# A change to a kernel

A Trainium2 kernel in raw Bass. Each change is traced through the code before it is run; then its result is given, and at the end why.

## The inputs

From the reference program:

~~~python
D_MODEL = 1024
BATCH = 1
SEQ = 1024
DEPTH = 2
DEC_BATCH = 8
DEC_SEQ = 8
PAST_LEN = 1024
PAGE_SIZE = 128
N_EVEN = (DEPTH + 1) // 2
N_ODD = DEPTH // 2
H_A = 8
DH_A = 64
FOX_W = H_A * DH_A
Q_BLOCK = 128
H_B = 8
DH_B = 64
RW_W = H_B * DH_B
R_W = 64
R_A = 64
R_V = 32
R_G = 128
RW_GN_EPS = 64e-5
H_C = 8
DK_C = 128
DV_C = 128
GDN_K = H_C * DK_C
GDN_V = H_C * DV_C
GDN_QKV = 2 * GDN_K + GDN_V
CONV_C = 4
GDN_CHUNK = 64
D_FF = 2816
CONV_F = 3
EPS = 1e-6
FOX_COLS = 4 * FOX_W + H_A
RW_COLS = 3 * RW_W + R_W + R_A + R_G
EV_IN = FOX_COLS + RW_COLS
EV_MIX = FOX_W + RW_W
OD_IN = GDN_QKV + GDN_V + 2 * H_C
kernel_name = 'fox_rwkv7_gdn_convffn_hybrid_step'
F32 = jnp.float32
~~~

The reference program's inputs, by name, type and shape:

~~~text
x_prompt: float32 [1, 1024, 1024]
x_sample: float32 [8, 8, 1024]
cache_fox_k: float32 [1, 80, 128, 8, 64]
cache_fox_v: float32 [1, 80, 128, 8, 64]
cache_fox_logf: float32 [1, 80, 128, 8]
state_rwkv: float32 [1, 8, 8, 64, 64]
state_rwkv_shift: float32 [1, 8, 1792]
state_gdn: float32 [1, 8, 8, 128, 128]
state_gdn_conv: float32 [1, 8, 3, 3072]
state_ffn_conv: float32 [2, 8, 2, 5632]
page_table: int32 [8, 8]
norm_mix: float32 [2, 1024]
norm_ffn: float32 [2, 1024]
norm_out: float32 [1024]
ev_w_in: float32 [1, 1024, 3848]
ev_w_out: float32 [1, 1024, 1024]
fox_b_f: float32 [1, 8]
fox_q_gain: float32 [1, 64]
fox_k_gain: float32 [1, 64]
rw_mu: float32 [1, 1792]
rw_w0: float32 [1, 512]
rw_w2: float32 [1, 64, 512]
rw_a0: float32 [1, 512]
rw_a2: float32 [1, 64, 512]
rw_g2: float32 [1, 128, 512]
rw_k_k: float32 [1, 512]
rw_k_a: float32 [1, 512]
rw_r_k: float32 [1, 8, 64]
rw_ln_w: float32 [1, 512]
rw_ln_b: float32 [1, 512]
rw_v0: float32 [0, 512]
rw_v1: float32 [0, 512, 32]
rw_v2: float32 [0, 32, 512]
od_w_in: float32 [1, 1024, 4112]
od_w_out: float32 [1, 1024, 1024]
gdn_conv_w: float32 [1, 4, 3072]
gdn_A_log: float32 [1, 8]
gdn_dt_bias: float32 [1, 8]
gdn_norm_w: float32 [1, 128]
ffn_w_up: float32 [2, 1024, 5632]
ffn_conv_w: float32 [2, 3, 5632]
ffn_conv_b: float32 [2, 5632]
ffn_w_down: float32 [2, 2816, 1024]
~~~

## The kernel

This version passes the check below. Parts that the changes do not touch are left out, as marked.

~~~python
from contextlib import ExitStack
import concourse.bass as bass
from concourse import mybir
F32 = mybir.dt.float32
F32R = mybir.dt.float32r
I32 = mybir.dt.int32
ACT = mybir.ActivationFunctionType
ALU = mybir.AluOpType
AX = mybir.AxisListType
P = 128
D = 1024
KD = D // P
# ... lines 13 to 16 left out
NT = SEQ // P
GROUPS = [(0, 364), (364, 364), (728, 360)]
GW = 364
H, DH = 8, 64
FOX_W = H * DH
FOX_COLS = 4 * FOX_W + H
RW_W = H * DH
R_W, R_A, R_G = 64, 64, 128
RW_COLS = 3 * RW_W + R_W + R_A + R_G
# ... lines 26 to 29 left out
DK = 128
# ... lines 31 to 35 left out
EPS = 1e-6
# ... lines 37 to 50 left out
    def sb(self, name, shape, dt=F32):
        return self.ctx.enter_context(self.nc.sbuf_tensor(f"{self.name}_{name}", shape, dt))
# ... lines 53 to 73 left out
def bc(ap, axis, n):
    shape = list(ap.shape)
    new = ap.unsqueeze(axis)
    shape.insert(axis, n)
    return new.to_broadcast(shape)
# ... lines 79 to 132 left out
def store_y(nc, C, xT, gain, y):
    with Phase(nc, "sty") as ph:
        pt = ph.ps("pt", [P, 2, KD, P])
        rows_sb = ph.sb("rows", [P, 2, D])
        junk = ph.sb("junk", [P, D])
# ... lines 138 to 163 left out
        def _(act):
            for i in range(N):
# ... lines 166 to 169 left out
                act.activation(junk[:rows, :], pt[:rows, i % 2].rearrange("p k t -> p (k t)"), ACT.Square,
                               accum_out=ss[:rows, i:i + 1]).then_inc(squared, 1)
# ... lines 172 to 181 left out
                pool.tensor_tensor(rstd[:rows, i:i + 1], ms[:rows, i:i + 1], C["half"][:rows, 0:1],
                                   ALU.pow).then_inc(rooted, 1)
# ... lines 184 to 194 left out
def norm(nc, C, name, xT, gain, xh, xl, conv=None):
# ... lines 196 to 204 left out
        (g_in, filled, squared_a, squared_d, summed, meaned, rooted, diagonal, spreads, normed, high, low) = (
            ph.sem(n) for n in ("g_in", "filled", "squared_a", "squared_d", "summed", "meaned", "rooted",
                                "diagonal", "spreads", "normed", "high", "low"))
# ... lines 208 to 249 left out
            pool.tensor_tensor(rstd[:], ms[:], C["half"][:, :N], ALU.pow).then_inc(rooted, 1)
# ... lines 251 to 276 left out
def project_rows(nc, name, xh, xl, w, cw, n, dst):
    with Phase(nc, name) as ph:
        loops, ragged = divmod(n, 2)
        NBUF, NACC = 2, 3
# ... lines 281 to 286 left out
        high, low, summed, evicted, pace = (ph.sem(s) for s in ("high", "low", "summed", "evicted", "pace"))
# ... lines 288 to 338 left out
        def evict(eng, c, t):
# ... lines 340 to 342 left out
            dst_, src = o[:rows, t % NACC, :], acc[t % NACC][:rows, :cw]
# ... lines 344 to 362 left out
def project_back(nc, name, srcs, mh, ml, w, xT):
    with Phase(nc, name) as ph:
# ... lines 365 to 370 left out
        high, low, summed, added, pace = (ph.sem(n) for n in ("high", "low", "summed", "added", "pace"))
# ... lines 372 to 434 left out
    rows, taps = NB * T1, T1 + 1
# ... lines 436 to 466 left out
    rows = T1 * (1 + NB)
# ... lines 468 to 492 left out
def conv_up(nc, C, name, xh, xl, w, taps, cw_sb, prev, tail, dst=None, wd=None, xT=None):
# ... lines 494 to 699 left out
def fox_prep(nc, C, p, q_gain, k_gain, b_f, qkA, sog, qTs, kTs, lfs, fk, fv, flf):
    A = DH + 2
    N = NT + 1
    with Phase(nc, "fxp") as ph:
# ... lines 704 to 746 left out
        def _(pool):
# ... lines 748 to 751 left out
            for i in range(N):
                r = rows_of(i)
                pool.wait_ge(meaned, i + 1)
                pool.tensor_tensor(rstd[:r], ms[:r], C["half"][:r, :2 * H], ALU.pow).then_inc(rooted, 1)
# ... lines 756 to 761 left out
        def _(act):
# ... lines 763 to 780 left out
            for i in range(N):
# ... lines 782 to 785 left out
                act.activation(sq[:r, i % 2], pf[:r, i % 2], ACT.Square).then_inc(squared, 1)
# ... lines 787 to 818 left out
        def _(dve):
# ... lines 820 to 840 left out
            for i in range(N):
# ... lines 842 to 844 left out
                dve.tensor_scalar(ms[:r], ss[:r], 1.0 / DH, EPS, ALU.mult, ALU.add).then_inc(meaned, 1)
# ... lines 846 to 856 left out
def fox_prompt(nc, C, qkA, sog, fv, mixT):
    A = DH + 2
    U = 2 * NT
    with Phase(nc, "fx") as ph:
# ... lines 861 to 869 left out
        S = [ph.ps(f"S{b}", [P, 2, 512]) for b in range(2)]
# ... lines 871 to 873 left out
        (v_in, masked, staged, scored, maxed, expd, turned, copied, valued, rinv, gated, o_turned, mixed) = (
            ph.sem(s) for s in ("v_in", "masked", "staged", "scored", "maxed", "expd", "turned", "copied",
                                "valued", "rinv", "gated", "o_turned", "mixed"))
# ... lines 877 to 888 left out
        def _(pe):
# ... lines 890 to 916 left out
            def body(i):
# ... lines 918 to 931 left out
                for half in range(2):
                    pe.wait_ge(mixed, i * 2 + (half + 1))
# ... lines 934 to 940 left out
        def _(act):
            act.sem_inc(expd, 2)
            act.sem_inc(mixed, 1)
            def exp(i, u):
                L = (u % NT + 1) * P
                act.wait_ge(maxed, i * U + (u + 1))
                act.activation(pr[:, u % 2, :L], S[u % 2].rearrange("p a b -> p (a b)")[:, :L], ACT.Exp,
                               bias=mx[:, u:u + 1], accum_out=rs[:, u:u + 1]).then_inc(expd, 1)
            def body(i):
# ... lines 950 to 957 left out
                for half in range(2):
                    act.wait_ge(o_turned, i * 2 + (half + 3))
                    act.copy(mixT[:, bass.ds(i, 1), half * 512:(half + 1) * 512].rearrange("p o t -> p (o t)"),
                             psM.rearrange("p a b -> p (a b)")).then_inc(mixed, 1)
# ... lines 962 to 965 left out
        def _(dve):
# ... lines 967 to 990 left out
            def finish(i, u):
# ... lines 992 to 994 left out
                dve.reciprocal(ri[:, b:b + 1], rs[:, b:b + 1]).then_inc(rinv, 1)
# ... lines 996 to 1004 left out
def fox_sample(nc, C, qTs, kTs, lfs, sog, fv, pool_k, pool_v, pool_lf, page_table, mixT):
    HQ = H * TS
    NK = PAST + TS
    with Phase(nc, "fs") as ph:
# ... lines 1009 to 1035 left out
        S = ph.ps("S", [P, 1024])
# ... lines 1037 to 1046 left out
        dve_step, pace = ph.sem("dve_step"), ph.sem("pace")
# ... lines 1048 to 1135 left out
        def _(act):
            act.wait_ge(gate_turned, 1)
            act.copy(sgT[:], psK[0][:, :, :NS]).then_inc(k_copied, 2)
            def body(i, b, j):
# ... lines 1140 to 1144 left out
                act.activation(pr[:], st[:], ACT.Exp, bias=mx[:], accum_out=rs[:]).then_inc(expd, 1)
# ... lines 1146 to 1151 left out
        def _(dve):
# ... lines 1153 to 1200 left out
            dve.wait_ge(dve_step, NB * step.per)
            dve.tensor_tensor(mixT[:, 0:4, SEQ:], red[:], sgT[:], ALU.mult)
GROUP = 4
def inverse_buffers(ph, T):
    return {n: [ph.sb(f"{n}{g}", [T, GROUP, T]) for g in range(2)] for n in ("NL", "X", "XT", "PX")}
def inverse_sems(ph):
    return {n: ph.sem(n) for n in ("n_level", "p_done", "p_copied", "x_done", "x_added")}
# ... lines 1208 to 1212 left out
def inverse_pool(pool, C, I, s, NT_, T, levels, i):
    for l in range(levels):
        for g in range(2):
            n = 2 * l + g
            if l:
                pool.wait_ge(s["p_done"], i * (2 * levels) + (n - 1))
            if l == 1:
                pool.wait_ge(s["x_added"], i * (2 * levels) + (n - 1))
            pool.tensor_tensor(I["NL"][g][:], NT_[:, g * GROUP:(g + 1) * GROUP, :],
                               bc(C["join"][:T, l, :T], 1, GROUP), ALU.mult).then_inc(s["n_level"], 1)
def inverse_pe(pe, C, I, s, PS, T, levels, i, between):
# ... lines 1224 to 1232 left out
    for l in range(levels):
        for g in range(2):
# ... lines 1235 to 1240 left out
            heads(PS[:, bank], I["NL"][g], lambda h: ident if l == 0 else I["X"][g][:, h, :])\
                .then_inc(s["p_done"], 1)
# ... lines 1243 to 1252 left out
def inverse_act(act, I, s, PS, T, levels, i):
    for l in range(1, levels):
        for g in range(2):
            n = 2 * l + g
            act.wait_ge(s["p_done"], i * (2 * levels) + (n + 1))
            act.copy(I["PX"][g][:], PS[:T, 3 * g, :].rearrange("p (h t) -> p h t", h=GROUP)[:, :, :T])\
                .then_inc(s["p_copied"], 1)
def inverse_dve(dve, C, I, s, PS, T, levels, i, between=None):
# ... lines 1261 to 1263 left out
    for l in range(levels):
        for g in range(2):
            n = 2 * l + g
            X, XT = I["X"][g], I["XT"][g]
            if l == 0:
                dve.wait_ge(s["p_done"], i * (2 * levels) + (n + 1))
# ... lines 1270 to 1296 left out
                step(pool.tensor_tensor(C["join"][:, l, :], blocks[:, l + 1, :], blocks[:, l, :], ALU.subtract))
# ... lines 1298 to 1303 left out
def rwkv(nc, C, sample, R, prw, state_in, shift_in, W, mixT, state_out, shift_out):
# ... lines 1305 to 1310 left out
    with Phase(nc, "rs" if sample else "rw") as ph:
# ... lines 1312 to 1315 left out
        rk = prv[:, 0:RW_W] if sample else ph.sb("rk", [T, RW_W])
# ... lines 1317 to 1327 left out
        at, rt = e0, e1
# ... lines 1329 to 1335 left out
        S = ph.sb("S", [P, NSEQ, PR, P])
# ... lines 1337 to 1342 left out
        I = inverse_buffers(ph, T)
        PS = ph.ps("PS", [P, 8, 512])
# ... lines 1345 to 1350 left out
        dve_step, pool_step, pace, dve_pace = (ph.sem(n) for n in ("dve_step", "pool_step", "pace", "dve_pace"))
# ... lines 1352 to 1401 left out
        def _(pool):
# ... lines 1403 to 1431 left out
            def body(i, last):
                step.turn(i)
                pool.wait_ge(s["squared"], i + 1)
                pool.tensor_tensor(r8[:], m8[:], C["half"][:T, :H], ALU.pow).then_inc(s["kk_rooted"], 1)
                pool.wait_ge(s["tilded"], i + 1)
                step(pool.tensor_tensor(rk[:], cur[:, 0:RW_W], kf[:], ALU.mult))
                pool.tensor_tensor(rk[:], rk[:], par["r_k"][:], ALU.mult).then_inc(s["rk_done"], 1)
# ... lines 1439 to 1448 left out
                pool.tensor_tensor(r8[:], m8[:], C["half"][:T, :H], ALU.pow).then_inc(s["y_rooted"], 1)
# ... lines 1450 to 1455 left out
        def _(act):
# ... lines 1457 to 1467 left out
            def body(i):
# ... lines 1469 to 1493 left out
                act.copy(u0[:], PS[:T, 6, :]).then_inc(s["u0_done"], 1)
# ... lines 1495 to 1498 left out
                act.activation(sq[:], y[:], ACT.Square).then_inc(s["y_squared"], 1)
# ... lines 1500 to 1506 left out
        def _(pe):
# ... lines 1508 to 1518 left out
            def body(i):
# ... lines 1520 to 1584 left out
                pe.wait_ge(s["u0_done"], i + 1)
# ... lines 1586 to 1624 left out
        def _(dve):
# ... lines 1626 to 1629 left out
            def body(i):
# ... lines 1631 to 1633 left out
                low = slice(3 * RW_W, RW_COLS)
                dve.tensor_tensor(cur[:, low], prv[:, low], raw[:, low], ALU.add).then_inc(s["low_shifted"], 1)
# ... lines 1636 to 1676 left out
                for n in range(4):
# ... lines 1678 to 1680 left out
                    src = PS[:T, 4 * gr + 2 * t:4 * gr + 2 * t + 2, :].rearrange("p q (m x) -> p q m x", m=2)
                    dst = (LB, LK)[t][:, gr * GROUP:(gr + 1) * GROUP].rearrange("p (m q) a t -> p q m (a t)", q=2)
                    keep = bc(bc(mask.rearrange("p a t -> p (a t)"), 1, 2), 1, 2)
                    dve.copy_predicated(dst, keep.bitcast(I32), src[:, :, :, :2 * T]).then_inc(s["masked"], 1)
# ... lines 1685 to 1697 left out
                else:
                    seg = bc(cols[:], 2, P)
                    for m in range(PR):
# ... lines 1701 to 1706 left out
                        for q in range(2):
                            rows = slice(q * DH, (q + 1) * DH)
                            src = PS[:, 0:2, :].rearrange("p a (b c) -> p (a b) c", c=P)
# ... lines 1710 to 1725 left out
def gdn_gates(nc, C, zba, A_log, dt_bias, beta, gate, K, rowg):
    with Phase(nc, "gg") as ph:
# ... lines 1728 to 1736 left out
        step_sem, zeroed, blocked = ph.sem("step"), ph.sem("zeroed"), ph.sem("blocked")
# ... lines 1738 to 1784 left out
        def _(dve):
# ... lines 1786 to 1791 left out
            step(dve.reciprocal(beta[:], eb[:]))
            dve.tensor_scalar(K["nbeta"][:], beta[:, 0:NT, :], -1.0, None, ALU.mult)
# ... lines 1794 to 1798 left out
            dve.tensor_scalar(K["nG"].rearrange("p n h -> p (n h)"), ps[:, 0:n], -1.0, None, ALU.mult)\
# ... lines 1800 to 1805 left out
BASE = 16
NBLK = P // BASE
ROWS = NBLK * H
TOP = 3
def gdn_prompt(nc, C, K, qkv, zba, rowg, scr, norm_w, mixT, state_out):
    HF = GROUP
    HB = P // 2
    blocks_d, x_d, xt_d = scr
    with Phase(nc, "gd") as ph:
        qk = [ph.sb(f"qk{b}", [P, 2 * H, P]) for b in range(4)]
        v = ph.sb("v", [P, H, P])
# ... lines 1817 to 1841 stand in the diff
        ident = C["ident"]
        slots = range(-2, NT + 2)
        def has(i):
            return 0 <= i < NT
        def heads(ap):
            return ap.rearrange("p (h t) -> p h t", h=HF)
        def half(g):
            return slice(g * HF, (g + 1) * HF)
# ... lines 1850 to 1852 left out
        def _(sp):
# ... lines 1854 to 1863 left out
            def load_row(i):
                if i:
                    sp.wait_ge(s["la_done"], 4 * i)
                sp.dma_start(E.rearrange("p h t -> p (h t)"),
# ... lines 1868 to 1873 left out
            def gather_blocks(i):
                sp.wait_ge(s["la_done"], 4 * i + 4)
                if i:
                    sp.wait_ge(s["sub_in"], 16 * i)
                for b in range(NBLK):
                    r = slice(b * BASE, (b + 1) * BASE)
                    sp.dma_start(blocks_d[b].rearrange("h r j -> r h j"), LAK[i % 2][r, :, r])\
                        .then_inc(s["blocks_out"], 16)
                sp.wait_ge(s["blocks_out"], 16 * NBLK * (i + 1))
                if i:
                    sp.wait_ge(s["sub_done"], i)
                sp.dma_start(subN[:], blocks_d.rearrange("b h r j -> (b h) r j")).then_inc(s["sub_in"], 16)
            def scatter_blocks(i):
                sp.wait_ge(s["sub_done"], i + 1)
                if i:
                    sp.wait_ge(s["xct_in"], 16 * NBLK * i)
                    sp.wait_ge(s["xc_in"], 16 * NBLK * i)
                sp.dma_start(xt_d.rearrange("b h c r -> (b h) c r"), subXT[:]).then_inc(s["x_out"], 16)
                sp.dma_start(x_d.rearrange("b h r c -> (b h) r c"), subX[:]).then_inc(s["x_out"], 16)
                sp.wait_ge(s["x_out"], 32 * (i + 1))
                if i:
                    sp.wait_ge(s["xt_set"], 2 * i)
                    sp.wait_ge(s["x_set"], 2 * i)
                for b in range(NBLK):
                    r = slice(b * BASE, (b + 1) * BASE)
                    sp.dma_start(XcT[r], xt_d[b].rearrange("h c r -> c h r")).then_inc(s["xct_in"], 16)
                for b in range(NBLK):
                    r = slice(b * BASE, (b + 1) * BASE)
                    sp.dma_start(Xc[r], x_d[b].rearrange("h r c -> r h c")).then_inc(s["xc_in"], 16)
# ... lines 1903 to 1909 left out
            for t in slots:
# ... lines 1911 to 1918 left out
                if has(t + 3) and t >= 0:
                    load_qk(t + 3)
                if has(t + 1) and t >= 0:
# ... lines 1922 to 1926 left out
        def _(pe):
            def rows(i, part):
                for g in range(2):
                    if part == "k":
                        pe.wait_ge(qk_in[i % 4], 16 * (i // 4 + 1))
                        pe.wait_ge(s["la_done"], 4 * min(i + 1, NT - 1) + 3 + g)
                    elif part == "q":
                        pe.wait_ge(s["ke_out"], 2 * i + g + 1)
                    else:
                        pe.wait_ge(s["v_in"], 16 * (i + 1))
                        pe.wait_ge(s["q_sq"], 2 * i + g + 1)
                    for h in range(HF):
                        f = g * HF + h
                        src = v[:, f, :] if part == "v" else qk[i % 4][:, f + (H if part == "k" else 0), :]
                        mm = pe.transpose(PS[:, 4 + g, h * P:(h + 1) * P], src, ident[:])
                    mm.then_inc(s[part + "_rows"], 1)
            def grams(i, uses):
                pair = qk[i % 4].rearrange("p (a h) t -> p h a t", a=2)
                for u in uses:
                    if u == 0:
                        pe.wait_ge(qk_in[i % 4], 16 * (i // 4 + 1))
                    if u >= 2:
                        pe.wait_ge(s["la_done"], 4 * i + u - 1)
                    elif i >= 2:
                        pe.wait_ge(s["vb_out"], 2 * (i - 2) + u + 1)
                    elif i:
                        pe.wait_ge(s["la_done"], 4 * (i - 1) + 3 + u)
                    for n in range(2):
                        h = 2 * u + n
                        mm = pe.matmul(PS[:, 4 + u % 2, n * 256:(n + 1) * 256], qk[i % 4][:, H + h, :], pair[:, h],
                                       start=True, stop=True)
                    mm.then_inc(s["gram"], 1)
            def product(i, q):
                for g in range(2):
# ... lines 1961 to 1967 stand in the diff
                        pe.wait_ge(s["xt_set"], 2 * i + g + 1)
                    if 2 * TOP * i + 2 * q:
                        pe.wait_ge(s["px_done"], 2 * TOP * i + 2 * (q - 1) + g + 1)
                    for h in range(HF):
                        x = xt(i, g)[:, h * P:(h + 1) * P]
# ... lines 1973 to 1979 stand in the diff
                l = 4 + q
                for g in range(2):
                    pe.wait_ge(s["px_done"], 2 * TOP * i + 2 * q + g + 1)
                    if q == 0:
                        pe.wait_ge(s["x_set"], 2 * i + g + 1)
                        if i:
                            pe.wait_ge(s["x_added"], 2 * TOP * (i - 1) + 2 * (TOP - 1) + g + 1)
                    for h in range(HF):
                        o = PS[:, 2 + g, h * P:(h + 1) * P]
                        x = XX[:, 0, g, h * P:(h + 1) * P]
                        if q < 2:
                            pe.matmul(half_columns(o, l, 0, P), PX[g][:, h, :], half_columns(x, l, 0, P), start=True,
                                      stop=True)
                            mm = pe.matmul(half_columns(o, l, 1, P), x, half_columns(PX[g][:, h, :], l, 1, P),
                                           start=True, stop=True)
                        else:
                            mm = pe.matmul(PS[:HB, 2 + g, h * HB:(h + 1) * HB], x[:HB, :HB], PX[g][:HB, h, :HB],
                                           start=True, stop=True)
                    mm.then_inc(s["x_sum"], 1)
            def state_product(i, part):
# ... lines 2000 to 2011 stand in the diff
                    mm.then_inc(s[part + "_sum"], 1)
            def solve(i):
                for g in range(2):
                    pe.wait_ge(s["qs_out"], 2 * i + g + 1)
                    pe.wait_ge(s["u0_done"], 2 * i + g + 1)
                    pe.wait_ge(s["x_added"], 2 * TOP * i + 2 * (TOP - 1) + g + 1)
                    for h in range(HF):
                        mm = pe.matmul(PS[:, 6 + g, h * P:(h + 1) * P], xt(i, g)[:, h * P:(h + 1) * P],
                                       vb[i % 2][:, g * HF + h, :], start=True, stop=True)
                    mm.then_inc(s["w_sum"], 1)
            def outputs(i):
                for g in range(2):
# ... lines 2024 to 2030 stand in the diff
                for g in range(2):
                    pe.wait_ge(s["o_out"], 2 * i + g + 1)
                    for h in range(g * HF, (g + 1) * HF):
                        mm = pe.matmul(PS[:, 6 + g, h % HF * P:(h % HF + 1) * P], ke[i % 2][:, h, :], w[:, h, :],
                                       start=True, stop=True)
                    mm.then_inc(s["s_sum"], 1)
            def turn_y(i):
# ... lines 2038 to 2043 stand in the diff
            for t in slots:
# ... lines 2045 to 2077 stand in the diff
        def _(act):
            def decay(i):
                act.wait_ge(s["row_in"], 16 * (i + 1))
                for h in range(H):
                    ins = act.activation(E[:, h, :], E[:, h, :], ACT.Abs, bias=K["nG"][:, i, h:h + 1])
                ins.then_inc(s["absd"], 1)
                act.wait_ge(s["absd"], i + 1)
                act.activation(E[:], E[:], ACT.Exp, scale=-1.0).then_inc(s["e_done"], 1)
            def squares_q(i):
                for g in range(2):
# ... lines 2088 to 2090 left out
                    elif i >= 2:
                        act.wait_ge(s["y_sq"], 2 * (i - 2) + 2)
                    elif i:
                        act.wait_ge(s["q_sq"], 2 * i)
# ... lines 2095 to 2101 stand in the diff
                    act.wait_ge(s["o_out"], 2 * i + g + 1)
                    if g:
                        act.wait_ge(s["y_sq"], 2 * i + 1)
                    else:
                        act.wait_ge(s["q_sq"], 2 * min(i + 1, NT - 1) + 2)
                        if i:
# ... lines 2108 to 2114 stand in the diff
                    act.wait_ge(s["k_rows"], 2 * i + g + 1)
                    if i >= 2:
                        act.wait_ge(s["s_sum"], 2 * (i - 2) + g + 1)
                    for h in range(HF):
                        f = g * HF + h
                        ins = act.activation(ke[i % 2][:, f, :], PS[:, 4 + g, h * P:(h + 1) * P], ACT.Copy,
                                             scale=K["eg"][:, 1, i, f:f + 1])
                    ins.then_inc(s["ke_out"], 1)
            def copy_product(i, q):
                for g in range(2):
                    act.wait_ge(s["p_done"], 2 * TOP * i + 2 * q + g + 1)
                    if q < 2:
                        ins = act.copy(PX[g][:], heads(PS[:, g, :]))
                    else:
                        ins = act.copy(PX[g][:HB, :, :HB],
                                       PS[:HB, g, :HF * HB].rearrange("p (h t) -> p h t", h=HF))
                    ins.then_inc(s["px_done"], 1)
            def out_qs(i):
                for g in range(2):
                    act.wait_ge(s["qs_sum"], 2 * i + g + 1)
                    if i:
                        act.wait_ge(s["y_turned"], 2 * (i - 1) + g + 1)
                    for h in range(HF):
                        f = g * HF + h
                        ins = act.activation(y[:, f, :], PS[:, 6 + g, h * P:(h + 1) * P], ACT.Copy,
                                             scale=K["eg"][:, 0, i, f:f + 1])
                    ins.then_inc(s["qs_out"], 1)
# ... lines 2142 to 2150 left out
            def store_y(i):
                if i == 0:
                    act.wait_ge(s["par_in"], 16)
                for g in range(2):
                    act.wait_ge(s["y_turned"], 2 * i + g + 1)
                    act.activation(mixT[:, half(g), i * P:(i + 1) * P], heads(PS[:, 6 + g, :]), ACT.Copy,
                                   scale=gain[:, 0:1]).then_inc(s["mixed"], 1)
            for t in slots:
# ... lines 2159 to 2175 stand in the diff
                    copy_product(t, 2)
                if old:
                    gate_z(t - 1)
                    square_y(t - 1)
        @block.gpsimd
        def _(pool):
            pool.memset(subX[:], 0.0).then_inc(s["zeroed"], 1)
            pool.wait_ge(s["zeroed"], 1)
            pool.memset(subX.rearrange("p r c -> p (r c)")[:, 0:BASE * BASE:BASE + 1], 1.0).then_inc(s["zeroed"], 1)
            pool.memset(S[:], 0.0).then_inc(s["zeroed"], 1)
            def level(i, q):
                for g in range(2):
                    pool.wait_ge(s["la_done"], 4 * i + 2 * g + 2)
                    if i:
# ... lines 2190 to 2208 stand in the diff
                for g in range(2):
                    if side:
                        pool.wait_ge(s["xct_in"], 16 * NBLK * (i + 1))
                        if i >= 2:
                            pool.wait_ge(s["w_sum"], 2 * (i - 2) + g + 1)
                        src, dst, done = XcT, xt(i, g), s["xt_set"]
                    else:
                        pool.wait_ge(s["xc_in"], 16 * NBLK * (i + 1))
                        if i:
                            pool.wait_ge(s["x_sum"], 2 * TOP * (i - 1) + 2 * (TOP - 1) + g + 1)
                        src, dst, done = Xc, XX[:, 0, g], s["x_set"]
                    pool.tensor_tensor(dst.rearrange("p (h b c) -> p h b c", h=HF, c=BASE), bc(src[:, half(g), :], 2, NBLK),
                                       bc(keep, 1, HF), ALU.mult).then_inc(done, 1)
            def scale_state(i):
                pool.wait_ge(s["qs_sum"], 2 * i + 2)
                if i:
                    pool.wait_ge(s["s_added"], 2 * i)
# ... lines 2226 to 2235 stand in the diff
                if old:
                    scale_state(t - 1)
                if nxt:
# ... lines 2239 to 2247 stand in the diff
            def substitute(i, first, last):
                if first == 1:
                    dve.wait_ge(s["zeroed"], 2)
                    dve.wait_ge(s["sub_in"], 16 * (i + 1))
                    if i:
                        dve.wait_ge(s["x_out"], 32 * i)
                for r in range(first, last):
                    step(dve.tensor_tensor(subP[:, :r, :r], bc(subN[:, r, :r], 1, r),
                                           subX[:, :r, :r].rearrange("p j c -> p c j"), ALU.mult))
                    step(dve.tensor_reduce(subX[:, r, :r], subP[:, :r, :r], AX.X, ALU.add))
                if last == BASE:
                    dve.tensor_copy(subXT[:], subX.rearrange("p r c -> p c r")).then_inc(s["sub_done"], 1)
            def add_join(i, q):
                for g in range(2):
                    dve.wait_ge(s["x_sum"], 2 * TOP * i + 2 * q + g + 1)
# ... lines 2263 to 2266 left out
                    else:
                        ins = dve.tensor_copy(heads(xt(i, g))[:HB, :, HB:],
                                              PS[:HB, 2 + g, :HF * HB].rearrange("p (h t) -> p h t", h=HF))
                    ins.then_inc(s["x_added"], 1)
            def out_ks(i):
                dve.wait_ge(s["nseg_done"], i + 1)
                for g in range(2):
                    dve.wait_ge(s["ks_sum"], 2 * i + g + 1)
                    dve.wait_ge(s["vb_out"], 2 * i + g + 1)
# ... lines 2276 to 2282 stand in the diff
                dve.wait_ge(s["nrb_done"], 2 * i + 2)
                for g in range(2):
                    dve.wait_ge(s["v_rows"], 2 * i + g + 1)
# ... lines 2286 to 2299 stand in the diff
                    hh = slice(2 * u, 2 * u + 2)
# ... lines 2301 to 2318 stand in the diff
                    dve.wait_ge(s["o_sum"], 2 * i + g + 1)
                    dve.wait_ge(s["qs_out"], 2 * i + g + 1)
                    dve.tensor_tensor(y[:, half(g), :], heads(PS[:, 6 + g, :]), y[:, half(g), :], ALU.add)\
                        .then_inc(s["o_out"], 1)
            def add_state(i):
                dve.wait_ge(s["s_scaled"], i + 1)
                for g in range(2):
                    dve.wait_ge(s["s_sum"], 2 * i + g + 1)
                    dve.tensor_tensor(S[:, half(g), :], heads(PS[:, 6 + g, :]), S[:, half(g), :], ALU.add)\
# ... lines 2328 to 2372 stand in the diff
    NSEQ = NB if sample else 1
    levels = 3 if sample else 7
    tok0 = SEQ if sample else 0
    tile0 = NT if sample else 0
    with Phase(nc, "gs" if sample else "gd") as ph:
# ... lines 2378 to 2380 left out
        gain = ph.sb("gain", [T, DK])
# ... lines 2382 to 2388 left out
        eg = ph.sb("eg", [T, 2, H])
        etot = ph.sb("etot", [P, NSEQ, H])
        gam = ph.sb("gam", [T, H, T])
        sq = ph.sb("sq", [T, 2 * H, DK])
        s16, m16, r16 = (ph.sb(n, [T, 2 * H]) for n in ("s16", "m16", "r16"))
        qn, kn, kb, ke, vb, u0, y0, w = (ph.sb(n, [T, H, DK]) for n in ("qn", "kn", "kb", "ke", "vb", "u0", "y0", "w"))
# ... lines 2395 to 2399 left out
        S = ph.sb("S", [P, NSEQ, H, DK])
        if sample:
            sT = ph.sb("sT", [P, H, 2, T])
            ux = ph.sb("ux", [T, NB, DK])
        I = inverse_buffers(ph, T)
        PS = ph.ps("PS", [P, 8, 512])
        inv = inverse_sems(ph)
        names = ("par_in setup q_in z_in gated_in spread_g gates_sum g_copied gates_exp rows_g diffed d_masked gam_done turned "
                 "squared meaned rooted normed scaled v_done t_turned t_copied gram masked st_prod st_copied ks_sum "
                 "ks_done qs_sum qs_done u0_done s_scaled w_sum w_done o_sum s_sum ux_done o_done ysq_done ym_done "
                 "y_rooted z_tanh z_done y_done y_turned tile_done state_done s_in out").split()
        s = {n: ph.sem(n) for n in names}
        dve_step, pool_step, pace, pool_pace = (ph.sem(n) for n in ("dve_step", "pool_step", "pace", "pool_pace"))
# ... lines 2413 to 2420 left out
        def two_banks(a, rows=T):
# ... lines 2422 to 2446 left out
        def _(pool):
# ... lines 2448 to 2457 left out
            def body(i):
# ... lines 2459 to 2467 left out
                pool.tensor_tensor(r16[:], m16[:], C["half"][:T, :2 * H], ALU.pow).then_inc(s["rooted"], 1)
                pool.wait_ge(s["normed"], i + 1)
                pool.tensor_tensor(kb[:], kn[:], bc(bt[:], 2, DK), ALU.mult).then_inc(s["scaled"], 1)
# ... lines 2471 to 2480 left out
                pool.tensor_tensor(S[:], S[:], bc(etot[:], 3, DK), ALU.mult).then_inc(s["s_scaled"], 1)
                pool.wait_ge(s["ym_done"], i + 1)
                pool.tensor_tensor(r16[:, 0:H], m16[:, 0:H], C["half"][:T, :H], ALU.pow).then_inc(s["y_rooted"], 1)
            tiles(pool, body)
        @block.scalar
        def _(act):
            act.sem_inc(s["tile_done"], 1)
            def body(i):
# ... lines 2489 to 2512 left out
                act.activation(ysq, y, ACT.Square).then_inc(s["ysq_done"], 1)
# ... lines 2514 to 2518 left out
        def _(pe):
            def body(i):
# ... lines 2521 to 2564 left out
                def state_product(n):
                    for h in range(H):
                        o = PS[:T, 6 + h // 4, (h % 4) * P:(h % 4 + 1) * P]
                        if sample:
                            mm = pe.matmul(o, sT[:, h, n, :], ident[:], start=True, stop=True)
                        else:
                            mm = pe.matmul(o, kqT[:, h, n, :], S[:, 0, h, :], start=True, stop=True)
                    return mm
                def between(l):
                    if l == 0:
                        state_product(0).then_inc(s["ks_sum"], 1)
                    elif l == 1:
                        pe.wait_ge(s["ks_done"], i + 1)
                        state_product(1).then_inc(s["qs_sum"], 1)
                pe.wait_ge(s["masked"], i * 2 + 2)
                inverse_pe(pe, C, I, inv, PS, T, levels, i, between)
                pe.wait_ge(s["u0_done"], i + 1)
# ... lines 2582 to 2591 left out
                mm.then_inc(s["o_sum"], 1)
# ... lines 2593 to 2612 left out
        def _(dve):
# ... lines 2614 to 2620 left out
            def body(i):
# ... lines 2622 to 2645 left out
                dve.tensor_tensor(kn[:], rows[:, H:2 * H, :], bc(r16[:, H:], 2, DK), ALU.mult).then_inc(s["normed"], 1)
# ... lines 2647 to 2649 left out
                for gr in range(2):
                    dve.wait_ge(s["gram"], i * 2 + (gr + 1))
                    src = PS[:T, 4 * gr:4 * gr + 2, :].rearrange("p c (m x) -> p (c m) x", m=2)[:, :, :2 * T]
# ... lines 2653 to 2655 left out
                def between(l):
                    if l == 0:
# ... lines 2658 to 2660 left out
                        dve.tensor_tensor(u0[:], u0[:], vb[:], ALU.subtract).then_inc(s["u0_done"], 1)
# ... lines 2662 to 2665 left out
                dve.wait_ge(s["o_sum"], i + 1)
# ... lines 2667 to 2681 left out
                dve.tensor_scalar(m16[:, 0:H], s16[:, 0:H], 1.0 / DK, EPS, ALU.mult, ALU.add).then_inc(s["ym_done"], 1)
# ... lines 2683 to 2688 left out
def trunk(nc, I, O, scratch):
# ... lines 2690 to 2692 left out
    with Phase(nc, "trunk") as top:
        C = {k: top.sb(k, [P, P]) for k in ("ident", "ones", "tri", "half", "blk", "blk_low", "blk_tri")}
        C["join"] = top.sb("join", [P, 7, P])
# ... lines 2696 to 2742 left out
        with Phase(nc, "odd_mix") as ph:
            mixT = ph.sb("mixT", [P, KD, NTOK])
            with Phase(nc, "odd_gdn") as pg:
                beta, gate = (pg.sb(n, [P, NT + 1, H]) for n in ("beta", "gate"))
                with Phase(nc, "odd_gp") as pp:
                    K = {"eg": pp.sb("eg", [P, 3, NT, H]), "nG": pp.sb("nG", [P, NT, H]),
                         "nbeta": pp.sb("nbeta", [P, NT, H]), "join": pp.sb("join", [P, 2, P]),
# ... lines 2750 to 2805 left out
    I = {n: nc.dram_tensor("in_" + n, arrays[n].shape, mybir.dt.from_np(arrays[n].dtype), kind="ExternalInput").ap()
         for n in _INS}
# ... lines 2808 to 2821 left out
~~~

## The check

Each version is built for the chip and then run in the instruction-level simulator with its race detector on. The run must end, and the outputs must be finite and agree with the reference within bounds. A version can fail by a data race, a semaphore race, a deadlock, NaN or inf, wrong values, a read of memory that it has not written, or a refusal by the build. The simulator fills memory that was never written with NaN and refuses most reads of bytes that still belong to an earlier tile. The race detector takes semaphore waits and drains, with what follows from them, as order. Queue order serves between TensorE's matmuls and transposes, except in the row-tile case below; on another engine it does not order a compute instruction's write after an earlier compute instruction's read, whatever the distance. It also counts as data races, when nothing orders them, two engines on one PSUM bank and 32-partition quadrant, reads included; two matmuls from different row tiles of one tiling mode into one bank and quadrant; and two Pool instructions in which different Q7 cores both read or both write the same 16 partitions, the cores being counted from each operand's start partition. A wait on an engine's compute instruction covers its earlier compute instructions. Most reads of SBUF or PSUM bytes last written under another tensor's name are refused, padding included.

## Change 1, to the kernel above

~~~diff
--- before.py
+++ after.py
@@ -1817,25 +1817,27 @@
         z = ph.sb("z", [P, GDN_W])
         E = ph.sb("E", [P, H, P])
         LAK = [ph.sb(f"LAK{b}", [P, H, P]) for b in range(2)]
-        LAQ = [ph.sb(f"LAQ{b}", [P, H, P]) for b in range(3)]
+        low = ph.sb("low", [P, H, HB])
+        LAQ = [ph.sb(f"LAQ{b}", [P, H, P]) for b in range(4)]
         ke = [ph.sb(f"ke{b}", [P, H, DK]) for b in range(2)]
         vb = [ph.sb(f"vb{b}", [P, H, DK]) for b in range(2)]
         XX = ph.sb("XX", [P, 3, 2, HF * P])
         NL = [[ph.sb(f"NL{q}{g}", [P, HF, P]) for g in range(2)] for q in range(2)]
         PX = [ph.sb(f"PX{g}", [P, HF, P]) for g in range(2)]
         w, y, S = (ph.sb(n, [P, H, DK]) for n in ("w", "y", "S"))
-        subN, subX, subXT, subP = (ph.sb(n, [ROWS, BASE, BASE]) for n in ("subN", "subX", "subXT", "subP"))
+        subN, subX, subP = (ph.sb(n, [ROWS, BASE, BASE]) for n in ("subN", "subX", "subP"))
+        subXT = subP
         Xc, XcT = (ph.sb(n, [P, H, BASE]) for n in ("Xc", "XcT"))
         junk = ph.sb("junk", [P, HF, P], mybir.dt.bfloat16)
         diag = ph.sb("diag", [P, 2, P], mybir.dt.bfloat16)
         gain = ph.sb("gain", [P, 1])
-        small = {n: ph.sb(n, [P, NT, H]) for n in ("ssq", "ssk", "mk", "rm", "rk", "nrb", "sneg", "nseg", "tq", "sy",
+        small = {n: ph.sb(n, [P, 4, H]) for n in ("ssq", "ssk", "mk", "rm", "rk", "nrb", "sneg", "nseg", "tq", "sy",
                                                    "my", "ry")}
         PS = ph.ps("PS", [P, 8, 512])
         names = ("par_in v_in row_in z_in zeroed q_rows k_rows v_rows q_sq mk_done nrb_done nseg_done absd e_done "
                  "ke_out vb_out gram la_done q_masked nl p_done px_done x_sum x_added ks_sum u0_done qs_sum qs_out w_sum "
                  "w_out o_sum o_out s_sum s_scaled s_added y_sq my_done ry_done z_done y_scaled y_done y_turned mixed out "
-                 "blocks_out sub_in sub_done x_out xc_in xct_in x_set xt_set dve_step").split()
+                 "low_out blocks_out sub_in sub_done x_out xc_in xct_in x_set xt_set dve_step").split()
         s = {n: ph.sem(n) for n in names}
         qk_in = [ph.sem(f"qk_in{b}") for b in range(4)]
         block = ph.block()
@@ -1961,7 +1963,7 @@
                     if q < 2:
                         pe.wait_ge(s["nl"], 4 * i + 2 * q + g + 1)
                     else:
-                        pe.wait_ge(s["la_done"], 4 * i + 4)
+                        pe.wait_ge(s["low_out"], i + 1)
                     if q:
                         pe.wait_ge(s["x_added"], 2 * TOP * i + 2 * (q - 1) + g + 1)
                     else:
@@ -1973,7 +1975,7 @@
                         if q < 2:
                             mm = pe.matmul(PS[:, g, h * P:(h + 1) * P], NL[q][g][:, h, :], x, start=True, stop=True)
                         else:
-                            mm = pe.matmul(PS[:HB, g, h * HB:(h + 1) * HB], LAK[i % 2][HB:, g * HF + h, :HB],
+                            mm = pe.matmul(PS[:HB, g, h * HB:(h + 1) * HB], low[HB:, g * HF + h, :],
                                            x[HB:, HB:], start=True, stop=True)
                     mm.then_inc(s["p_done"], 1)
             def join(i, q):
@@ -2000,12 +2002,13 @@
                 for g in range(2):
                     if part == "ks":
                         if i:
-                            pe.wait_ge(s["mixed"], 2 * (i - 1) + g + 1)
                             pe.wait_ge(s["s_added"], 2 * (i - 1) + g + 1)
                         else:
                             pe.wait_ge(s["zeroed"], 1)
                     else:
                         pe.wait_ge(s["u0_done"], 2 * i + g + 1)
+                        if i:
+                            pe.wait_ge(s["mixed"], 2 * (i - 1) + g + 1)
                     for h in range(g * HF, (g + 1) * HF):
                         mm = pe.matmul(PS[:, 6 + g, h % HF * P:(h % HF + 1) * P],
                                        qk[i % 4][:, h + (H if part == "ks" else 0), :], S[:, h, :], start=True, stop=True)
@@ -2024,7 +2027,7 @@
                     pe.wait_ge(s["w_out"], 2 * i + g + 1)
                     pe.wait_ge(s["q_masked"], 2 * i + g + 1)
                     for h in range(g * HF, (g + 1) * HF):
-                        mm = pe.matmul(PS[:, 6 + g, h % HF * P:(h % HF + 1) * P], LAQ[i % 3][:, h, :], w[:, h, :],
+                        mm = pe.matmul(PS[:, 6 + g, h % HF * P:(h % HF + 1) * P], LAQ[i % 4][:, h, :], w[:, h, :],
                                        start=True, stop=True)
                     mm.then_inc(s["o_sum"], 1)
             def state_update(i):
@@ -2038,6 +2041,8 @@
                 pe.wait_ge(s["y_done"], i + 1)
                 for g in range(2):
                     pe.wait_ge(s["s_added"], 2 * i + g + 1)
+                    if has(i + 1):
+                        pe.wait_ge(s["u0_done"], 2 * (i + 1) + g + 1)
                     for h in range(g * HF, (g + 1) * HF):
                         mm = pe.transpose(PS[:, 6 + g, h % HF * P:(h % HF + 1) * P], y[:, h, :], ident[:])
                     mm.then_inc(s["y_turned"], 1)
@@ -2045,33 +2050,37 @@
                 new, now, old, gone = has(t + 2), has(t), has(t - 1), has(t - 2)
                 if now:
                     product(t, 0)
+                if old:
+                    state_product(t - 1, "ks")
+                if now:
+                    rows(t, "k")
+                    join(t, 0)
+                    rows(t, "q")
                 if gone:
                     turn_y(t - 2)
                 if now:
-                    rows(t, "k")
-                if old:
-                    state_product(t - 1, "ks")
-                if now:
-                    join(t, 0)
-                    rows(t, "q")
+                    product(t, 1)
+                    rows(t, "v")
                 if old:
                     state_product(t - 1, "qs")
+                if new:
+                    grams(t + 2, (0,))
                 if now:
-                    product(t, 1)
-                    rows(t, "v")
                     join(t, 1)
+                if new:
+                    grams(t + 2, (1,))
                 if old:
                     solve(t - 1)
                 if new:
-                    grams(t + 2, (0, 1))
+                    grams(t + 2, (2,))
                 if now:
                     product(t, 2)
                 if old:
                     outputs(t - 1)
+                if new:
+                    grams(t + 2, (3,))
                 if now:
                     join(t, 2)
-                if new:
-                    grams(t + 2, (2, 3))
                 if old:
                     state_update(t - 1)
         @block.scalar
@@ -2095,7 +2104,7 @@
                     for h in range(HF):
                         f = g * HF + h
                         ins = act.activation(junk[:, h, :], PS[:, 4 + g, h * P:(h + 1) * P], ACT.Square,
-                                             accum_out=small["ssq"][:, i, f:f + 1])
+                                             accum_out=small["ssq"][:, i % 4, f:f + 1])
                     ins.then_inc(s["q_sq"], 1)
             def square_y(i):
                 for g in range(2):
@@ -2108,7 +2117,7 @@
                             act.wait_ge(s["y_sq"], 2 * i)
                     for h in range(HF):
                         f = g * HF + h
-                        ins = act.activation(junk[:, h, :], y[:, f, :], ACT.Square, accum_out=small["sy"][:, i, f:f + 1])
+                        ins = act.activation(junk[:, h, :], y[:, f, :], ACT.Square, accum_out=small["sy"][:, i % 4, f:f + 1])
                     ins.then_inc(s["y_sq"], 1)
             def keys(i):
                 for g in range(2):
@@ -2159,17 +2168,17 @@
                 new, now, old, gone = has(t + 2), has(t), has(t - 1), has(t - 2)
                 if now:
                     copy_product(t, 0)
-                if gone:
-                    store_y(t - 2)
                 if now:
                     keys(t)
                     squares_q(t)
-                if old:
-                    out_qs(t - 1)
+                if gone:
+                    store_y(t - 2)
                 if now:
                     copy_product(t, 1)
                 if new:
                     decay(t + 2)
+                if old:
+                    out_qs(t - 1)
                 if old:
                     copy_w(t - 1)
                 if now:
@@ -2190,19 +2199,23 @@
                         pool.wait_ge(s["p_done"], 2 * TOP * (i - 1) + 2 * q + g + 1)
                     pool.tensor_tensor(NL[q][g][:], LAK[i % 2][:, half(g), :],
                                        bc(K["join"][:, q, :], 1, HF), ALU.mult).then_inc(s["nl"], 1)
+            def low_quarter(i):
+                if i:
+                    pool.wait_ge(s["p_done"], 2 * TOP * i)
+                pool.tensor_copy(low[:], LAK[i % 2][:, :, :HB]).then_inc(s["low_out"], 1)
             def scales(i):
                 pool.wait_ge(s["mk_done"], 4 * i + 4)
-                pool.tensor_tensor(small["rk"][:, i, :], small["mk"][:, i, :], C["half"][:, :H], ALU.pow)\
+                pool.tensor_tensor(small["rk"][:, i % 4, :], small["mk"][:, i % 4, :], C["half"][:, :H], ALU.pow)\
                     .then_inc(s["nrb_done"], 1)
-                pool.tensor_tensor(small["nseg"][:, i, :], small["sneg"][:, i, :], K["eg"][:, 0, i, :], ALU.mult)\
+                pool.tensor_tensor(small["nseg"][:, i % 4, :], small["sneg"][:, i % 4, :], K["eg"][:, 0, i, :], ALU.mult)\
                     .then_inc(s["nseg_done"], 1)
                 pool.wait_ge(s["nrb_done"], 2 * i + 1)
-                pool.tensor_tensor(small["nrb"][:, i, :], small["rk"][:, i, :], K["nbeta"][:, i, :], ALU.mult)\
+                pool.tensor_tensor(small["nrb"][:, i % 4, :], small["rk"][:, i % 4, :], K["nbeta"][:, i, :], ALU.mult)\
                     .then_inc(s["nrb_done"], 1)
             def mask_q(i):
                 for g in range(2):
                     pool.wait_ge(s["la_done"], 4 * i + 2 * g + 2)
-                    pool.tensor_tensor(LAQ[i % 3][:, half(g), :], LAQ[i % 3][:, half(g), :],
+                    pool.tensor_tensor(LAQ[i % 4][:, half(g), :], LAQ[i % 4][:, half(g), :],
                                        bc(C["tri"][:], 1, HF), ALU.mult).then_inc(s["q_masked"], 1)
             def expand(i, side):
                 keep = K["blk16"].rearrange("p (b c) -> p b c", c=BASE)
@@ -2226,10 +2239,12 @@
                 pool.tensor_tensor(S[:], S[:], bc(K["eg"][:, 2, i, :], 2, DK), ALU.mult).then_inc(s["s_scaled"], 1)
             def root_y(i):
                 pool.wait_ge(s["my_done"], i + 1)
-                pool.tensor_tensor(small["ry"][:, i, :], small["my"][:, i, :], C["half"][:, :H], ALU.pow)\
+                pool.tensor_tensor(small["ry"][:, i % 4, :], small["my"][:, i % 4, :], C["half"][:, :H], ALU.pow)\
                     .then_inc(s["ry_done"], 1)
             for t in slots:
                 new, nxt, old = has(t + 2), has(t + 1), has(t - 1)
+                if has(t - 2):
+                    root_y(t - 2)
                 if nxt:
                     scales(t + 1)
                     mask_q(t + 1)
@@ -2239,9 +2254,8 @@
                     level(t + 1, 0)
                     level(t + 1, 1)
                     expand(t + 1, 1)
+                    low_quarter(t + 1)
                     expand(t + 1, 0)
-                if old:
-                    root_y(t - 1)
         @block.vector
         def _(dve):
             step = Chain(dve, s["dve_step"])
@@ -2276,7 +2290,7 @@
                     for h in range(HF):
                         f = g * HF + h
                         ins = dve.scalar_tensor_tensor(vb[i % 2][:, f, :], PS[:, 6 + g, h * P:(h + 1) * P],
-                                                       small["nseg"][:, i, f:f + 1], vb[i % 2][:, f, :], ALU.mult,
+                                                       small["nseg"][:, i % 4, f:f + 1], vb[i % 2][:, f, :], ALU.mult,
                                                        ALU.subtract)
                     ins.then_inc(s["u0_done"], 1)
             def values(i):
@@ -2286,14 +2300,14 @@
                     if i >= 2:
                         dve.wait_ge(s["w_sum"], 2 * (i - 2) + g + 1)
                     dve.tensor_tensor(vb[i % 2][:, half(g), :], heads(PS[:, 4 + g, :]),
-                                      bc(small["nrb"][:, i, half(g)], 2, DK), ALU.mult).then_inc(s["vb_out"], 1)
+                                      bc(small["nrb"][:, i % 4, half(g)], 2, DK), ALU.mult).then_inc(s["vb_out"], 1)
             def mask_grams(i, uses):
                 if uses[0] == 0 and i >= 2:
                     dve.wait_ge(s["nl"], 4 * (i - 2) + 4)
-                    dve.wait_ge(s["p_done"], 2 * TOP * (i - 2) + 2 * TOP)
+                    dve.wait_ge(s["low_out"], i - 1)
                     dve.wait_ge(s["blocks_out"], 16 * NBLK * (i - 1))
-                if uses[0] == 0 and i >= 3:
-                    dve.wait_ge(s["o_sum"], 2 * (i - 3) + 2)
+                if uses[0] == 0 and i >= 4:
+                    dve.wait_ge(s["o_sum"], 2 * (i - 4) + 2)
                 for u in uses:
                     dve.wait_ge(s["gram"], 4 * i + u + 1)
                     src = PS[:, 4 + u % 2, :].rearrange("p (h a t) -> p h a t", h=2, a=2)
@@ -2301,18 +2315,18 @@
                     for n in range(2):
                         f = 2 * u + n
                         ins = dve.scalar_tensor_tensor(diag[:, n, :], src[:, n, 1, :], 1.0, ident[:], ALU.mult, ALU.mult,
-                                                       accum_out=small["ssk"][:, i, f:f + 1])
+                                                       accum_out=small["ssk"][:, i % 4, f:f + 1])
                     step(ins)
-                    step(dve.tensor_scalar(small["mk"][:, i, hh], small["ssk"][:, i, hh], 1e-6, None, ALU.add))
-                    step(dve.reciprocal(small["rm"][:, i, hh], small["mk"][:, i, hh]))
-                    step(dve.tensor_tensor(small["sneg"][:, i, hh], small["rm"][:, i, hh], K["nbeta"][:, i, hh], ALU.mult))
+                    step(dve.tensor_scalar(small["mk"][:, i % 4, hh], small["ssk"][:, i % 4, hh], 1e-6, None, ALU.add))
+                    step(dve.reciprocal(small["rm"][:, i % 4, hh], small["mk"][:, i % 4, hh]))
+                    step(dve.tensor_tensor(small["sneg"][:, i % 4, hh], small["rm"][:, i % 4, hh], K["nbeta"][:, i, hh], ALU.mult))
                     dve.sem_inc(s["mk_done"], 1)
                     dve.wait_ge(s["e_done"], i + 1)
                     for n in range(2):
                         f = 2 * u + n
-                        dve.scalar_tensor_tensor(LAK[i % 2][:, f, :], src[:, n, 1, :], small["sneg"][:, i, f:f + 1],
+                        dve.scalar_tensor_tensor(LAK[i % 2][:, f, :], src[:, n, 1, :], small["sneg"][:, i % 4, f:f + 1],
                                                  E[:, f, :], ALU.mult, ALU.mult)
-                    dve.tensor_tensor(LAQ[i % 3][:, hh, :], src[:, :, 0, :], E[:, hh, :], ALU.mult)\
+                    dve.tensor_tensor(LAQ[i % 4][:, hh, :], src[:, :, 0, :], E[:, hh, :], ALU.mult)\
                         .then_inc(s["la_done"], 1)
             def out_o(i):
                 for g in range(2):
@@ -2328,45 +2342,47 @@
                         .then_inc(s["s_added"], 1)
             def mean_y(i):
                 dve.wait_ge(s["q_sq"], 2 * i + 2)
-                step(dve.tensor_scalar(small["tq"][:, i, :], small["ssq"][:, i, :], EPS * DK, EPS * DK * 1e-6, ALU.mult,
+                step(dve.tensor_scalar(small["tq"][:, i % 4, :], small["ssq"][:, i % 4, :], EPS * DK, EPS * DK * 1e-6, ALU.mult,
                                        ALU.add))
                 dve.wait_ge(s["y_sq"], 2 * i + 2)
-                dve.scalar_tensor_tensor(small["my"][:, i, :], small["sy"][:, i, :], 1.0 / DK, small["tq"][:, i, :],
+                dve.scalar_tensor_tensor(small["my"][:, i % 4, :], small["sy"][:, i % 4, :], 1.0 / DK, small["tq"][:, i % 4, :],
                                          ALU.mult, ALU.add).then_inc(s["my_done"], 1)
             def scale_y(i):
                 dve.wait_ge(s["ry_done"], i + 1)
-                dve.tensor_tensor(y[:], y[:], bc(small["ry"][:, i, :], 2, DK), ALU.mult).then_inc(s["y_scaled"], 1)
+                dve.tensor_tensor(y[:], y[:], bc(small["ry"][:, i % 4, :], 2, DK), ALU.mult).then_inc(s["y_scaled"], 1)
                 dve.wait_ge(s["y_scaled"], i + 1)
                 dve.wait_ge(s["z_done"], i + 1)
                 dve.tensor_tensor(y[:], y[:], z.rearrange("p (h d) -> p h d", h=H), ALU.mult).then_inc(s["y_done"], 1)
             for t in slots:
                 new, nxt, now, old = has(t + 2), has(t + 1), has(t), has(t - 1)
+                if old:
+                    out_ks(t - 1)
                 if has(t - 2):
                     scale_y(t - 2)
                 if nxt:
                     substitute(t + 1, 1, 6)
-                if old:
-                    out_ks(t - 1)
-                if nxt:
-                    substitute(t + 1, 6, 10)
                 if now:
                     add_join(t, 0)
                 if nxt:
-                    substitute(t + 1, 10, BASE)
+                    substitute(t + 1, 6, BASE)
                 if now:
                     values(t)
+                if new:
+                    mask_grams(t + 2, (0,))
+                if now:
                     add_join(t, 1)
                 if new:
-                    mask_grams(t + 2, (0, 1))
+                    mask_grams(t + 2, (1,))
+                if new:
+                    mask_grams(t + 2, (2,))
                 if old:
                     out_o(t - 1)
+                if new:
+                    mask_grams(t + 2, (3,))
                 if now:
                     add_join(t, 2)
                 if old:
                     add_state(t - 1)
-                if new:
-                    mask_grams(t + 2, (2, 3))
-                if old:
                     mean_y(t - 1)
 def gdn(nc, C, sample, qkv, zba, beta, gate, norm_w, state_in, mixT, state_out):
     T = NS if sample else P
~~~

### Trace

1. Hunks, in order.
- Buffers: new `low` [P,H,64]; `LAQ` 3→4; `subXT = subP`; `small` [P,NT,H]→[P,4,H]; new semaphore `low_out`.
- PE `product` q=2: waits `low_out`, reads `low[HB:]` instead of `LAK`.
- PE `state_product`: the `mixed` wait moves from "ks" to "qs"; banks 6, 7.
- PE `outputs`: `LAQ[i % 4]`. `turn_y`: new wait on `u0_done` of tile i+1.
- PE slot loop reordered; `grams` split into single uses; banks 4, 5.
- ACT: `small` index `i % 4`; `store_y` after `squares_q`, `out_qs` after `decay`.
- Pool: new `low_quarter`; `root_y` moves to the start of the next slot.
- DVE: `mask_grams` waits `low_out >= i-1`, `o_sum` for i>=4; `out_ks` first in the slot; loop reordered.

2. Space. Per partition: `low` +2048 B, `LAQ` +4096 B, `subXT` −1024 B, `small` 12×128 = −1536 B; net +3584 B. The total cannot be formed from the printed lines.

3. Who writes `low` before the first read? `pool.tensor_copy(low[:], LAK[i % 2][:, :, :HB])` covers all of it. Source ready: `level(i,1)` stands earlier on Pool and waits `la_done >= 4i+4` at g=1, which is all four uses. Reader `product(i,2)` waits `low_out >= i+1`. Overwrite waits `p_done >= 6i`, the last increment of `product(i-1,2)`. Both operands start at partition 0, so each Q7 core keeps its own 16 partitions; SBUF only. In the matmul `low[HB:]` and `x[HB:, HB:]` both start at 64. The overwrite of `LAK[i % 2]` waits `low_out >= i-1`, reached by `low_quarter(i-2)`. Closed.

4. Alias `subXT = subP`. `dve.tensor_copy(subXT[:], ...)` follows the last `step(tensor_reduce(... subP ...))`. `Chain` is left out; `dve.sem_inc(s["mk_done"], 1)` straight after a `step` and the self-dependent `substitute` steps show that `step` waits on its own instruction. The copy fills all of `subP`, under the same name. The DMA read of tile i−1 is covered by `x_out >= 32 * i` before `substitute(i,1,6)` writes `subP`. Is `subX` still intact? It is a separate buffer. The alias is safe.

5. Banks 6, 7 in the new order for slot t: ks(t−1), turn_y(t−2), qs(t−1), solve, outputs, state_update.
- ks(i) waits `s_added` of i−1, the last reader of the bank (`add_state`). `store_y(i-2)` lies earlier: qs(i−1) waited `mixed >= 2(i-2)+g+1`.
- turn_y(i) waits `u0_done >= 2(i+1)+g+1`, so `out_ks(i+1)` has read; for i=7, `s_added` alone suffices.
- qs(i) waits `mixed` of i−1, so `store_y(i-1)` has read the transposes.
- solve waits `qs_out`; `outputs` waits `w_out`; `state_update` waits `o_out`.
Each write follows the previous reader.

6. `y` and `vb`. `out_qs(i)` waits `y_turned` of i−1; unchanged. `out_ks(i)` waits `vb_out` and `ks_sum`; `values(i)` ran in the slot before. `scale_y(i)` waits `ry_done`, after `my_done`, after `y_sq`. `root_y(t-2)` opens Pool slot t and needs `mean_y(t-2)` from the end of DVE slot t−1; the last, t=9, is inside `range(-2, 10)`.

7. Banks 4, 5. `rows(i,"k")` waits `la_done >= 4·min(i+1,7)+3+g`, produced by slot i−1 for i<7. `grams(i, u<2)` waits `vb_out` of i−2, u≥2 waits `la_done >= 4i+u-1`, the mask of use u−2 in the same bank. For i=1: u=0 waits 3, u=1 waits 4. Splitting `uses` leaves these values as they were, and `uses[0] == 0` still fires once per tile.

8. Progress, middle slot t=3.
- PE product(3,0) needs `nl`, `xt_set` from Pool slot 2. ks(2) needs `add_state(1)`, DVE slot 2.
- DVE `out_ks(2)`, `scale_y(1)` (Pool `root_y(1)` first in its slot), substitute(4,1,6), `add_join(3,0)` after join(3,0).
- ACT copy_product(3,0), keys, squares_q, then `store_y(1)` after turn_y(1), which needs `y_done` and `u0_done` from above.
- product(3,1), rows v, qs(2) (`mixed` 3, 4 from `store_y(1)`), grams(5,0) needs `values(3)`, which follows substitute(4,6,16).
- `mask_grams(5,0)` waits `low_out >= 4`: `low_quarter(3)` in Pool slot 2. It waits `e_done` from `decay(5)`, after copy_product(3,1); product(3,1) is already issued.
- join(3,1), grams(5,1), solve(2) needs `out_qs(2)`, after decay on ACT. grams(5,2) needs mask 0; product(3,2) needs `low_out >= 4`; outputs(2); grams(5,3) needs mask 1.
- Pool slot 3: `scale_state(2)` needs qs(2); `level(4,q)` needs `p_done` of product(3,q); `expand(4,1)` needs the scatter and `w_sum` of tile 2; `low_quarter(4)` needs `p_done >= 24`, product(3,2); `expand(4,0)` needs join(3,2). None of those PE steps waits on Pool slot 3 work beyond `root_y`. `add_state(2)` needs `s_scaled`, early in that slot.
The order of the SP loop, lines 1911 to 1926, is partly left out. Its printed waits on other engines (`la_done`, `sub_done`, `xt_set`, `x_set`) show no cycle. Slots −2, −1, 8, 9 only drop work.

9. `LAQ` ring. `mask_grams(i,0)` formerly came after `out_o`'s predecessor slot; it writes `LAQ[i % 4]`, last read by `outputs(i-4)`, waited as `o_sum >= 2(i-4)+2`. For i=4: 2, both groups of tile 0. `mask_q(i-4)` is covered through `q_masked` in `outputs`.

10. `small` ring, tile i against i−4 (i=4..7). Is each overwrite ordered after the old read?
- `ssk`, `rm`: DVE only, with `step` waits between.
- `mk`, `sneg`: read by Pool `scales(i-4)`; DVE `values(i-4)` waited `nrb_done`, which follows both on Pool; written two slots later.
- `rk`, `nseg`, `nrb`: `scales(i)` waits `mk_done >= 4i+4`. That `sem_inc` follows a `step` wait in slot i−2, later than `values(i-4)` and `out_ks(i-4)`; a wait covers earlier instructions. The Pool read of `rk(i-4)` precedes `nrb_done`, seen by DVE.
- `ssq(i)`: `squares_q(i)` follows `q_rows`, after rows(i,"k") waited `la_done` of tile min(i+1,7), later on DVE than `mean_y(i-4)`.
- `sy(i)`: waits `o_out` of i. `tq`, `my`: after `scale_y(i-4)` waited `ry_done`. `ry(i)`: waits `my_done`.
Whether `accum_out` adds to an old value: the Trainium skill does not say plainly. In the kernel above, which passes, `exp(i, u)` of `fox_prompt` reuses each `rs[:, u:u + 1]` as `accum_out` for every `i`, so it overwrites.

11. Moved ACT blocks. `store_y` and `out_qs` keep their own waits. `junk` order is still squares_q(t), then square_y(t−1), matching the `y_sq` and `q_sq` waits. `E`: `load_row(i)` waits `la_done >= 4i`, unchanged. `XX`: `expand(i,0)` waits join(i−1,2), whose chain covers `add_join(i-1,1)`. The wait before ke's overwrite, `s_sum` of i−2, is untouched.

12. PE row tiles. product(t,2) (rows 64–127) writes banks 0, 1, join(t,2) banks 2, 3; the new neighbour grams(t+2,3) writes bank 5. No shared bank.

13. Weighing. No race, cycle or unwritten read was found. The riskiest new access is turn_y(i) writing banks 6, 7 between ks(i+1) and qs(i+1), closed by `pe.wait_ge(s["u0_done"], 2 * (i + 1) + g + 1)` and the moved `mixed` wait. Open points are the 3.5 KiB of growth and the unprinted SP order. The version is expected to pass.

Verdict before the run: it passes the check (chance of passing: 77 in 100).

### Result

The version passed the check. It also gave the right result on a Trainium2 chip.

## Why change 1 passed

A near version failed with a data race:

~~~text
RaceCondition: Serialization hazard (Pool instruction with Q7 core 4 reading SBUF partitions 64-79 then Pool instruction with Q7 core 0 reading SBUF partitions 64-79): the earlier instruction is Pool instruction #673 and engine Pool is only synchronized with Pool instructions through #663 when the current instruction issues; two Q7 cores both reading, or both writing, the same 16 SBUF partitions at the same time can corrupt data and hang the Pool engine (seen on trn2 hardware). Make the Pool engine wait for the earlier instruction's completion before it issues the current one.
Earlier instruction:
[cut]
~~~

From that version to this one:

~~~diff
--- before.py
+++ after.py
@@ -2203,5 +2203,5 @@
                 if i:
                     pool.wait_ge(s["p_done"], 2 * TOP * i)
-                pool.tensor_copy(low[HB:], LAK[i % 2][HB:, :, :HB]).then_inc(s["low_out"], 1)
+                pool.tensor_copy(low[:], LAK[i % 2][:, :, :HB]).then_inc(s["low_out"], 1)
             def scales(i):
                 pool.wait_ge(s["mk_done"], 4 * i + 4)
~~~

The most exposed place is the new Pool copy in `low_quarter`. Only rows 64–127 are consumed (`low[HB:, g * HF + h, :]` in `product`), yet the copy covers all partitions: `pool.tensor_copy(low[:], LAK[i % 2][:, :, :HB])`.

The rule, from the check and the message: Q7 cores are counted from each operand's start partition, and two unsynchronized Pool instructions must not have different cores both read, or both write, the same 16 partitions.

The near version copied `low[HB:]` from `LAK[i % 2][HB:, :, :HB]`. Starting at 64, its core 0 reads partitions 64–79. In a start-0 instruction core 4 reads them (16·4 = 64). That is the message's pair. #673 is not printed; it is likely `level` or `expand(t + 1, 1)`, which precede the copy. The copy's only wait, `p_done`, is on TensorE and is absent for i=0; the message finds Pool synchronized with itself only through #663.

With start 0, the copy gives every core the same partitions as its neighbours do, so no Pool-on-Pool wait is needed. The message states the hazard can corrupt data and hang Pool on trn2; no chip run of the near version is shown. The data itself is ordered by `la_done >= 4i+4` in `level`, `low_out` and `p_done >= 6i`.

The trace in hindsight. Step 3 decided it: "Both operands start at partition 0, so each Q7 core keeps its own 16 partitions". Steps 5 and 10 closed banks 6, 7 and the `small` ring.

Step 8's "`mixed` 3, 4 from `store_y(1)`" holds on a recount: qs(2) waits 2·1+g+1 = 3, 4.

Resting on left-out lines: step 4 and step 10 (`step` waiting inside `Chain`), step 5 (`w_out` from `copy_w`), step 8 (SP order), step 11 (part of the `squares_q` waits). Step 10's `accum_out` overwrite was inferred from the earlier pass.

The result settles the 3584 B growth, the SP order and the reused `accum_out` slots.

To carry over. When a change adds a Pool compute instruction, compare its operands' start partitions with those of the Pool instructions around it: a slice starting at 64 beside start-0 neighbours that reach past partition 64 can have different Q7 cores both read, or both write, the same 16 partitions, unless a wait or an explicit drain on Pool covers the earlier instruction's completion.
